# A change to a kernel

A Trainium2 kernel in raw Bass. Each change is traced through the code before it is run; then its result is given, and at the end why.

## The inputs

From the reference program:

~~~python
D_MODEL = 1024
BATCH = 1
SEQ = 512
DEPTH = 1
HEAD_DIM = 64
N_ATTN_HEADS = 8
N_DELTA_HEADS = 8
ATTN_WIDTH = N_ATTN_HEADS * HEAD_DIM
DELTA_WIDTH = N_DELTA_HEADS * HEAD_DIM
MIX_WIDTH = ATTN_WIDTH + DELTA_WIDTH
DILATED_BRANCHES = ((128, 1), (512, 4), (2048, 16))
PAD_UNIT = 2048
N_BUCKETS = 32
MAX_DISTANCE = 2048
CONV_WIDTH = 4
CHUNK = 64
D_FF = (8 * D_MODEL + 3 * 256 - 1) // (3 * 256) * 256
IN_WIDTH = 3 * ATTN_WIDTH + 4 * DELTA_WIDTH + 2 * N_DELTA_HEADS
EPS = 1e-6
NEG_INF = -1e30
DEPTH_2 = 2
A_HEADS = 4
A_DK = 128
A_DV = 128
A_WIDTH = A_HEADS * A_DV
B_HEADS = 4
B_DK = 64
B_DV = 128
B_QK = B_HEADS * B_DK
B_WIDTH = B_HEADS * B_DV
C_HEADS = 4
C_DK = 64
C_DV = 128
C_QK = C_HEADS * C_DK
C_WIDTH = C_HEADS * C_DV
GLA_RANK = 16
GLA_TAU = 16.0
N_BRANCH = 3
N_IN = 5 * A_WIDTH + 2 * B_QK + 2 * B_WIDTH + 2 * C_QK + 2 * C_WIDTH + 2 * GLA_RANK + N_BRANCH * D_MODEL
D_FF_2 = ((8 * D_MODEL + 3 * 256 - 1) // (3 * 256)) * 256
ROPE_BASE = 10000.0
def setup_inputs(seed=0):
    out = dict(first_inputs(seed))
    for name, value in second_inputs(seed + 1).items():
        if name != "x":
            out[name + "_2"] = value
    return out
def setup_inputs(seed=0):
    import zlib
    import numpy as np
    out = dict(_drawn_inputs(seed))
    spreads = {}
    factors = {}
    for name, (base, spread) in spreads.items():
        noise = np.random.default_rng([zlib.crc32(name.encode()), seed]).standard_normal(out[name].shape)
        drawn = base * np.exp(spread * noise) if base else spread * noise
        out[name] = __import__('jax').numpy.asarray(drawn.astype(out[name].dtype))
    for name, factor in factors.items():
        out[name] = (out[name] * factor).astype(out[name].dtype)
    return out
~~~

## The kernel

This version passes the check below. Parts that the changes do not touch are left out, as marked.

~~~python
import math
from contextlib import ExitStack
import numpy as np
import concourse.bass as bass
from concourse import mybir
F32 = mybir.dt.float32
F32R = mybir.dt.float32r
U8 = mybir.dt.uint8
ALU = mybir.AluOpType
ACT = mybir.ActivationFunctionType
P = 128
S = 512
D = 1024
KD = D // P
# ... lines 15 to 41 left out
def plan():
# ... lines 43 to 53 left out
    def job(kind, layer, i, every=2):
        whole = kind != "down" or i % 3 == 2
        chunk = whole and (kind == "down" or sum(x[0] == "job" for x in steps + [("job",)]) % every == 0)
        if chunk and (kind, i) in LAST_OUT:
            ada_chunk()
        steps.append(("job", kind, layer, i))
        if chunk and (kind, i) not in LAST_OUT:
            ada_chunk()
    def mix(kind, layer, i, fill=(), ahead=0):
# ... lines 63 to 72 left out
    def ffn(layer):
        for f in range(11):
            job("gate", layer, f)
# ... lines 76 to 94 left out
    for i, kind in enumerate(IN1):
# ... lines 96 to 98 left out
        job(kind, 0, i, every=2 if kind == "conv" else 1)
# ... lines 100 to 110 left out
    for L in range(1, LAYERS2 + 1):
        steps.append(("norm", 2 * L))
        for x, kind in enumerate(("aqf", "abg", "av")):
# ... lines 114 to 124 left out
        for c in range(4):
            job("pa", L, c)
        for kind in ("bq", "bk", "bv"):
# ... lines 128 to 132 left out
        for kind, c in (("gb", 2), ("pb", 0), ("pb", 1), ("cq", 0), ("ck", 0), ("cl", 0)):
# ... lines 134 to 137 left out
        mix("c", L, 0, (("pb", 2), ("gb", 3), ("pb", 3)))
# ... lines 139 to 143 left out
        for c in range(4):
            job("pc", L, c)
# ... lines 146 to 156 left out
GATE_AT = {"a": [24, 26, 38, 40, 42, 44, 46, 48], "b": [38, 42, 54, 56, 32, 34, 32, 34],
           "c": [48, 50, 38, 42, 46, 88, 32, 34]}
TOKEN_MAJOR = {"va", "av", "bv", "cv"}
def source(kind, layer, i):
    w = "" if layer == 0 else "_2"
    l2 = max(layer - 1, 0)
    if kind in ("qa", "ka", "va", "conv", "zd"):
# ... lines 164 to 168 left out
    if kind in ("aqf", "abg"):
        return "w_in_2", l2, 0, 8, tuple(SPLIT2["a" + x] + P * i for x in kind[1:]), CW
    if kind in SPLIT2:
        return "w_in_2", l2, 0, 8, (SPLIT2[kind] + CW * i,), CW
    if kind in ("pa", "pb", "pc"):
# ... lines 174 to 176 left out
    if kind in ("gate", "up"):
# ... lines 178 to 184 left out
def jobs_of(steps):
# ... lines 186 to 188 left out
    for n, s in enumerate(steps):
# ... lines 190 to 205 left out
        _, kind, layer, i = s
        j.kind, j.layer, j.i = kind, layer, i
# ... lines 208 to 214 left out
        j.act0, j.dve0 = act, dve
        if j.last:
            bank += 1
            if kind in ("up", "pa", "pb", "pc", "wout", "down"):
# ... lines 219 to 237 left out
STEPS, FILLED = plan()
EMBEDDED = {n for x in FILLED.values() for n, _ in x}
LOADS, JOBS, PRODUCTS, FREED, WTOTAL = jobs_of(STEPS)
# ... lines 241 to 293 left out
def program(nc, wstream, x_in, params_in, relb_in, walpha_in, cond_in, const_in, out):
    ctx = ExitStack()
    with ctx:
# ... lines 297 to 385 left out
        macc = arena("macc", 16, [KD, S])
# ... lines 387 to 419 left out
        gate_at = {kb: arena(f"gate_at_{kb}", kb, [S]) for kb in sorted({x for v in GATE_AT.values() for x in v})}
# ... lines 421 to 442 left out
        names = """ba_turned ba_in table params_in const_in ones_set raw0 raw1 raw2 w_rounded w_split gemm_done ada_mac
            c_table act_evac dve_evac cact_ready lb_max lb_exp lb_dve bias_ps bias_rows
# ... lines 445 to 452 left out
            c_in c_logit c_act c_dve c_lanes m_add m_high m_low""".split()
# ... lines 454 to 495 left out
        for st in STEPS:
# ... lines 497 to 506 left out
        for st in STEPS:
# ... lines 508 to 516 left out
        def adds_before(n):
            return sum(2 for x in STEPS[:n] if x[0] == "job" and x[1] in ("pa", "pb", "pc"))
# ... lines 519 to 533 left out
        HALVED = [JOBS[n].w for n, x in enumerate(STEPS) if x[0] == "job" and (x[1], x[3]) in (("wout", 3), ("down", 11))]
        def after_short(n):
            if n in EMBEDDED or STEPS[n][1] not in ("pa", "pc"):
# ... lines 537 to 539 left out
        def forgets(st):
            return sum(1 for x in STEPS[:STEPS.index(st) + 1] if x[:2] == ("mix", "a"))
        FIRST = {m: r_ for r_, m in EARLY.items()}
        SECOND = {next(m for m in range(m_ + 1, len(STEPS)) if STEPS[m][0] == "job"): r_ for m_, r_ in FIRST.items()}
        BANK_OF = {JOBS[n].bank: n for n, x in enumerate(STEPS) if x[0] == "job" and JOBS[n].last}
        def unscaled(r):
            return (U0H, U0L) if r == 0 else (UH, UL) if r % 2 else (HH, HL)
        def all_read(r):
            return next(JOBS[m].w for m, x in enumerate(STEPS) if x[:2] == ("job", "down") and x[2] == ffns(r) - 1
                        and x[3] == 0) if r % 2 == 0 else JOBS[STEPS.index(("job", "wout", r // 2, 0))].w
        def segment(t):
            return slice(SEG[t % 4], SEG[t % 4] + P * (t % 4 + 1))
        def tile_count(r, k):
            js = [JOBS[m] for m in range(NORM_STEP[r]) if m in JOBS and JOBS[m].kind in ("wout", "down")
                  and JOBS[m].last][-4:]
            return js[k // 2].dve - 1 + k % 2 if js else 0
        def mod_ready_count(layer, group):
            for m, x in enumerate(STEPS):
                if x[:3] == ("mod", layer, group):
                    return JOBS[m].dve
# ... lines 560 to 576 left out
        OUT1 = STEPS.index(("job", "wout", 0, 1))
        def evacuated(*job):
            return JOBS[STEPS.index(("job",) + job)].act
        ATTENTION = STEPS.index(("attn", 0))
# ... lines 581 to 622 left out
                nxt += 1
            for dst, src in (const("ident", ident[:, :]), const("sibling", sibling[:, :, :].rearrange("p l j -> p (l j)")),
                             const("blockones", blockones[:, :]), const("upto", upto[:, :]),
                             const("choose", choose[:, :])):
                sp.dma_start(dst, src).then_inc(s["const_in"], 16)
            while nxt < len(LOADS):
                load(nxt)
                nxt += 1
            for c in range(4):
                sp.wait_ge(s["out_ready"], 2 * c + 2)
                sp.dma_start(out[:, 2 * c:2 * c + 2, :], ost[:, 2 * c:2 * c + 2, :]).then_inc(s["out_stored"], 16)
            sp.wait_ge(s["out_stored"], 64)
        @block.gpsimd
        def _(pool):
            pool.memset(ones[:, :], 1.0).then_inc(s["ones_set"], 1)
            pool.memset(eps[:, :], EPS).then_inc(s["ones_set"], 1)
            def bias():
                pool.wait_ge(s["bias_rows"], 2)
                pool.dma_start(bias_dram, bias_row[0:8, :]).then_inc(s["bias_stored"], 16)
            def toeplitz(h):
                if h == 3:
                    pool.wait_ge(s["gemm_done"], gemm_before(ATTENTION))
                elif h > 3:
                    pool.wait_ge(s["a_biased"], 8 * (h // 2 - 1))
                pool.wait_ge(s["bias_stored"], 16)
                pool.wait_ge(s["gemm_done"], 1)
                skew = bass.AP(bias_dram.tensor, bias_dram.offset + h * TOEP + 1, [[1, P], [1, S]])
                pool.dma_start(toeps[h % 4], skew).then_inc(s[f"toep{h % 4}"], 16)
            def lane_products(u, st, g1, gt, q, QQ):
                pool.tensor_tensor(QQ[:, :, :], bc(q, [0, 2], [1, S]), g1[:, :, :], ALU.mult
                                   ).then_inc(s["lanes"], 1)
                b = 1
                for k in range(7):
                    if k:
                        pool.wait_ge(s["lanes"], 8 * u + 1 + k)
                    dst, i0, i1 = tree_step(g1, gt, b)
                    pool.tensor_tensor(dst, i0, i1, ALU.mult).then_inc(s["lanes"], 1)
                    b *= 2
            for n, st in enumerate(STEPS):
                if st[0] == "square":
                    r, c = st[1:]
                    for k in range(2 * c, 2 * c + 2):
                        if k:
                            pool.wait_ge(s["n_square"], KD * r + k + 1)
                            if k == 1:
                                pool.wait_ge(s["n_rstd"], r)
                                pool.tensor_tensor(nadd[:, :], nsq[:, 0, :], nsq[:, 1, :], ALU.add
                                                   ).then_inc(s["n_add"], 1)
                            else:
                                pool.wait_ge(s["n_add"], 5 * (r - 1) + k - 1)
                                pool.tensor_tensor(nadd[:, :], nadd[:, :], nsq[:, k % 2, :], ALU.add
                                                   ).then_inc(s["n_add"], 1)
                if st[0] == "renorm" and st[1] < 2:
                    for k in range(4 * st[1], 4 * st[1] + 4):
                        if k:
                            pool.wait_ge(s["e_square"], k + 1)
                            if k > 1:
                                pool.wait_ge(s["e_add"], k - 1)
                            pool.tensor_tensor(eadd[:, :], esq[:, 0, :] if k == 1 else eadd[:, :], esq[:, k, :],
                                               ALU.add).then_inc(s["e_add"], 1)
                if st[0] == "length":
                    c = st[1]
                    pool.wait_ge(s["conv_silu"], 2 * c + 2)
                    if c >= 2:
                        pool.wait_ge(s["dn_sum"], c - 1)
                    pool.tensor_tensor(csq[:, c % 2, :, :], CO[:, 2 * c:2 * c + 2, :], CO[:, 2 * c:2 * c + 2, :],
                                       ALU.mult).then_inc(s["dn_sq"], 1)
                if st[0] == "start":
                    bias()
                    pool.wait_ge(s["bias_stored"], 16)
                    pool.wait_ge(s["const_in"], 16 * NCONST)
                    pool.tensor_copy(masks[:, :, :], sibling[:, :, :]).then_inc(s["ones_set"], 1)
                if st[0] == "conv" and st[1] == 0:
                    for h in range(3):
                        toeplitz(h)
                if st[:2] == ("job", "bq"):
                    pool.wait_ge(s["mixed"], heads_done(n))
                    pool.wait_ge(s["h_low"], heads_done(n))
                    for name, dst in (("gamma", bgam[:, :, :].rearrange("p h u -> p (h u)")),
                                      ("cos", brot[:, 0:S]), ("sin", brot[:, S:2 * S]),
# ... lines 703 to 708 stand in the diff
                    pool.dma_start(aw[0:32, :, :], walpha_in[st[2] - 1]).then_inc(s["c_in"], 16)
                if st == ("attn", 0):
                    toeplitz(3)
                if st[0] == "attn" and st[1] in (4, 8):
                    for h in range(st[1], st[1] + 2) if st[1] == 4 else range(6, 8):
                        toeplitz(h)
                if st == ("attn", 0):
                    pool.wait_ge(s["conv_step"], 48)
                    a, c = CONST["halves"]
                    pool.dma_start(halves[:, :, :].rearrange("p l j -> p (l j)"), const_in[:, a:a + c]
                                   ).then_inc(s["halves_in"], 16)
                if st[0] == "delta":
                    pool.wait_ge(s["a_turned"], 16)
                    pool.wait_ge(s["a_out"], 16)
                    pool.wait_ge(s["dg_pool"], 5)
                    pool.wait_ge(s["dg_cum"], 5)
                    pool.wait_ge(s["halves_in"], 16)
                    def growth(p):
                        if p:
                            pool.wait_ge(s["d_rows"], p)
                        pool.tensor_tensor(chunks(dGU[:, :]), half_mask(7), heads_of(3, p),
                                           ALU.mult).then_inc(s["d_gu"], 1)
                        if p:
                            pool.wait_ge(s["d_sub"], p)
                        pool.tensor_tensor(chunks(dNG[:, :]), half_mask(8), heads_of(4, p),
                                           ALU.add).then_inc(s["d_ng"], 1)
                    def mask(p, l):
                        t = dMT[:, l % 2, :] if l else dM0[:, :]
                        if l == 0:
                            pool.wait_ge(s["d_at"], p + 1)
                            if p:
                                pool.wait_ge(s["d_dt0"], p)
                        elif l <= 2:
                            if p:
                                pool.wait_ge(s["d_x"], 5 * p - (0 if l == 1 else 1))
                        else:
                            pool.wait_ge(s["d_x"], 5 * p + l - 2)
                        pool.tensor_tensor(chunks(t), chunks(dAT[p % 2][:, :]), half_mask(l), ALU.mult
                                           ).then_inc(s["d_m"], 1)
                    growth(0)
                    for l in range(3):
                        mask(0, l)
                    growth(1)
                    for p in range(4):
                        for l in range(3, 6):
                            mask(p, l)
                        if p < 3:
                            mask(p + 1, 0)
                            if p < 2:
                                growth(p + 2)
                            mask(p + 1, 1)
                            mask(p + 1, 2)
                if st[0] == "mix" and st[1] == "a":
                    layer, h = st[2:]
                    u, a = units[st], aslot[h % 2]
                    pool.wait_ge(s["prep"], 3 * forgets(st))
                    lane_products(u, st, a["G1"], a["GT"], a["q"][:, :], a["QQ"])
                if st[0] == "decay":
                    layer, pr = st[1:]
                    u = units["mix", "c", layer, pr]
                    cu = 2 * (layer - 1) + pr
                    pool.wait_ge(s["c_lanes"], 2 * cu + 2)
                    lane_products(u, st, cG1, cGT, cq[:, pr, :], cQQ)
        @block.scalar
        def _(act):
            A = act.activation
            ready = [0]
            def ready_ln():
                if ready[0]:
                    act.wait_ge(s["table"], ready[0])
                A(table_col[:, :], eps[:, :], ACT.Ln).then_inc(s["table"], 1)
                ready[0] += 1
            def split(wi):
                j = PRODUCTS[wi]
                act.wait_ge(raw_in[j.load % RAW], 16 * (j.load // RAW + 1))
                if wi > 1:
                    act.wait_ge(s["gemm_done"], wi - 1)
                A(WH[:, wi % 2, 0:j.size], raw[:, j.load % RAW, 0:j.size], ACT.Copy).then_inc(s["w_rounded"], 1)
            act.wait_ge(s["params_in"], 16)
            act.wait_ge(s["ones_set"], 2)
# ... lines 789 to 798 left out
            def squares(r, tiles):
                for k in tiles:
                    square(r, k)
                if 0 < r < FINAL:
                    for k in tiles:
# ... lines 804 to 807 left out
                        act.wait_ge(s["dve_evac"], tile_count(r, k))
                        unscaled_high(r, k)
            def shift_high(r):
# ... lines 811 to 813 left out
                else:
                    act.wait_ge(s["dve_evac"], mod_ready_count(layer, g))
# ... lines 816 to 819 left out
            def square(r, k):
                if r == DOUBLE:
                    return
                if True:
# ... lines 824 to 827 left out
                    else:
                        act.wait_ge(s["dve_evac"], tile_count(r, k))
# ... lines 830 to 834 left out
            def rstd(r):
                if r:
                    squares(r, LATE[r])
                if r:
                    if r in EARLY:
                        split(JOBS[EARLY[r]].w + 1)
# ... lines 841 to 845 left out
            def norm(n, r):
# ... lines 847 to 851 left out
                if NORM_MOD[r]:
# ... lines 853 to 855 left out
                    for k in range(KD):
                        if r and r % 2 == 0:
                            act.wait_ge(s["f_used"], 8 * (r // 2 - 1) + k + 1)
                        if k == 5 and r in EARLY:
                            act.wait_ge(s["gemm_done"], JOBS[EARLY[r]].w + 1)
# ... lines 861 to 866 left out
            def evacuate(n, j, kind, layer, i):
# ... lines 868 to 871 left out
                if n in FIRST:
# ... lines 873 to 880 left out
                    elif kind == "gate":
# ... lines 882 to 912 left out
                elif kind == "gate":
# ... lines 914 to 918 left out
                elif kind in ("aqf", "abg", "av"):
                    hd = heads_done(STEPS.index(("job", "aqf", layer, 0)) if kind == "av" else n)
# ... lines 921 to 935 left out
                elif kind in ("bq", "bk"):
                    act.wait_ge(s["m_add"], adds_before(n))
# ... lines 938 to 949 left out
                elif kind in ("cq", "ck"):
                    act.wait_ge(s["m_add"], adds_before(n))
# ... lines 952 to 966 left out
                elif kind in ("ga", "gb", "gc"):
                    if adds_before(n):
                        act.wait_ge(s["m_add"], adds_before(n))
# ... lines 970 to 972 left out
                    for m in range(2):
                        put(gate_at[GATE_AT[kind[1]][2 * i + m]][:, :], o[m][:, :], ACT.Sigmoid)
            def begin(n):
                if STEPS[n] == ("job", "wout", 0, 0):
                    return
                if JOBS[n].w + 1 < len(PRODUCTS) and n not in SECOND:
                    split(JOBS[n].w + (2 if n in FIRST else 1))
            def end(n):
                j = JOBS[n]
                _, kind, layer, i = STEPS[n]
                if j.last and kind not in ("wout", "down", "up", "pa", "pb", "pc"):
                    evacuate(n, j, kind, layer, i)
                if kind == "up":
                    f = 11 * layer + i
                    for m in range(2):
                        act.wait_ge(s["dve_evac"], j.dve0 + m + 1)
# ... lines 989 to 1019 left out
            def delta():
# ... lines 1021 to 1087 left out
                split(JOBS[OUT1].w)
# ... lines 1089 to 1152 left out
            def finish(st, heads_, hd, group):
# ... lines 1154 to 1157 left out
                if ADDS[0]:
                    act.wait_ge(s["m_add"], ADDS[0])
# ... lines 1160 to 1194 left out
            for n, st in enumerate(STEPS):
# ... lines 1196 to 1255 left out
                elif st[0] == "merge":
                    r = st[1] - 1
                    act.wait_ge(s["gemm_done"], JOBS[STEPS.index(("job", "gc", st[1], 3))].w + 1)
                    for k in range(2 * st[2], 2 * st[2] + 2):
                        act.wait_ge(s["m_add"], 24 * r + 16 + k + 1)
                        A(HH[:, k, :], macc[:, k, :], ACT.Copy).then_inc(s["m_high"], 1)
                elif st[0] == "mix":
# ... lines 1263 to 1280 left out
                    for level in range(10):
# ... lines 1282 to 1292 left out
                        if later and level == 1:
                            head_high(own, hd - 1, i - 1, gemm_before(STEPS.index(("mix", kind, layer, i - 1))))
# ... lines 1295 to 1299 left out
        def _(dve):
# ... lines 1301 to 1315 left out
            TT(small[:, 5, :], small[:, 2, :], small[:, 3, :], ALU.add).then_inc(s["lb_dve"], 1)
# ... lines 1317 to 1322 left out
            TT(small[:, 7, :], small[:, 2, :], small[:, 3, :], ALU.add).then_inc(s["lb_dve"], 1)
# ... lines 1324 to 1329 left out
            TS(rest[:, :, :], lbound[:, :, :], -1.0, 1.0, ALU.mult, ALU.add).then_inc(s["lb_dve"], 1)
            TT(gfin2[:, :], par("g_final", 0, 8), par("g_final", 0, 8), ALU.mult).then_inc(s["g_square"], 1)
            dve.wait_ge(s["g_square"], 1)
            TS(gfin2[:, :], gfin2[:, :], EPS, None, ALU.add).then_inc(s["g_square"], 1)
            def ada_chunk(j):
# ... lines 1335 to 1337 left out
                for t in range(2):
                    src = raw[:, j.load % RAW, D * t:D * (t + 1)]
                    k = 2 * c + t
                    dve.tensor_tensor_reduce(src, src, ctab[:, :], 1.0, 0.0, ALU.mult, ALU.add,
                                             mod[:, layer, g, k:k + 1]).then_inc(s["ada_mac"], 1)
            def squares(tiles):
                for k in tiles:
                    dve.wait_ge(s["dve_evac"], tile_count(DOUBLE, k))
# ... lines 1346 to 1352 left out
            def columns(r):
                name, at = NORM_G[r]
                if NORM_MOD[r]:
                    layer, g = NORM_MOD[r]
                    dve.wait_ge(s["dve_evac"], mod_ready_count(layer, g + 1))
                    if r > 1:
                        dve.wait_ge(s["n_scaled"], 8 * r)
                    STT(acol[:, :], mod[:, layer, g + 1, :], 1.0, par(name, at, 8), ALU.add, ALU.mult
# ... lines 1361 to 1370 left out
                    STT(L[:, k, :], xT[:, k, :], acol[:, k:k + 1], H[:, k, :].bitcast(F32), ALU.mult, ALU.subtract
                        ).then_inc(s["n_ulow"], 1)
                    if k == 0 and r:
                        shift_low(r)
            def shift_low(r):
                layer, g = NORM_MOD[r]
                dve.wait_ge(s["n_mod"], 2 * r + 1)
                TT(mod2[:, :, 1], mod[:, layer, g, :], mod2[:, :, 0].bitcast(F32), ALU.subtract
                   ).then_inc(s["n_mod"], 1)
            def post(n, r):
                f = JOBS[EARLY[r]]
                dve.wait_ge(s["gemm_done"], f.w + 1)
                dve.wait_ge(s["n_bias_ps"], r + 1)
                dve.tensor_copy(mbias[:, 0, :], bank[5][:, 2 * P:2 * P + 2]).then_inc(s["n_bias"], 1)
                dve.wait_ge(s["n_bias"], 2 * r + 1)
                TS(mbias[:, 1, :], mbias[:, 0, :], -1.0 if r else 0.125, None, ALU.mult).then_inc(s["n_bias"], 1)
                if f.kind == "aqf" and heads_done(n):
                    dve.wait_ge(s["mixed"], heads_done(n))
                for m in range(2):
                    t = SG[:, m, :] if f.kind == "gate" else qa[:, m, :] if f.kind == "qa" else aslot[0]["G1"][:, 1, :] if m else aslot[0]["q"][:, :]
                    TT(t, bank[2 * (f.bank % 2) + m][:, :], nr[:, :], ALU.mult).then_inc(s["n_post"], 1)
            def norm(n, r):
                if NORM_MOD[r]:
                    layer, g = NORM_MOD[r]
                if r == 0:
                    dve.wait_ge(s["dve_evac"], mod_ready_count(layer, g))
                    shift_low(0)
                    split(1)
                if r == DOUBLE:
                    squares(LATE[r])
                if r and r in EARLY:
                    unscaled_low(r, LATE[r])
                    split(JOBS[EARLY[r]].w + 1)
                dve.wait_ge(s["n_rstd"], r + 1)
                def low(k):
                    dve.wait_ge(s["n_high"], 8 * r + k + 1)
                    STT(HL[:, k, :], nt[:, k % 2, :], mod[:, layer, g, k:k + 1], HH[:, k, :].bitcast(F32),
                        ALU.add, ALU.subtract).then_inc(s["n_low"], 1)
                for k in range(KD):
                    if r == FINAL:
                        STT(ost[:, k, :], xT[:, k, :], par("g_out", k), nr[:, :], ALU.mult, ALU.mult
                            ).then_inc(s["out_ready"], 1)
                        continue
                    if k >= 2:
                        dve.wait_ge(s["n_low"], 8 * r + k - 1)
                    STT(nt[:, k % 2, :], xT[:, k, :], acol[:, k:k + 1], nr[:, :], ALU.mult, ALU.mult
                        ).then_inc(s["n_scaled"], 1)
                    if k:
                        low(k - 1)
                if NORM_MOD[r]:
                    low(KD - 1)
                if r in EARLY:
                    post(n, r)
            def evacuate(n, j, kind, layer, i):
                o = [bank[2 * (j.bank % 2) + m] for m in range(2)]
                if (kind, layer, i) == ("wout", 1, 0):
                    dve.wait_ge(s["renormed"], KD)
                for m in range(2):
                    if j.w in HALVED and m == 0:
                        dve.wait_ge(s["gemm_half"], HALVED.index(j.w) + 1)
                    else:
                        dve.wait_ge(s["gemm_done"], j.w + 1)
                    if kind in ("wout", "down"):
                        g = 2 if kind == "wout" else 5
                        k = 2 * (i if kind == "wout" else i // 3) + m
                        dve.wait_ge(s["dve_evac"], mod_ready_count(layer, g))
                        STT(xT[:, k, :], o[m][:, :], mod[:, layer, g, k:k + 1], xT[:, k, :],
                            ALU.mult, ALU.add).then_inc(s["dve_evac"], 1)
                    elif kind == "up":
                        dve.wait_ge(s["act_evac"], j.act0)
                        TT(SG[:, m, :], SG[:, m, :], o[m][:, :], ALU.mult).then_inc(s["dve_evac"], 1)
                    else:
                        gate = gate_at[GATE_AT[kind[1]][2 * i + m]]
                        dve.wait_ge(s["act_evac"], evacuated("g" + kind[1], layer, i))
                        TT(gate[:, :], gate[:, :], o[m][:, :], ALU.mult).then_inc(s["dve_evac"], 1)
                if kind == "up":
                    f = 11 * layer + i
                    for m in range(2):
                        dve.wait_ge(s["f_high"], 2 * f + m + 1)
                        TT(AL[:, 2 * i + m, :], SG[:, m, :], AH[:, 2 * i + m, :].bitcast(F32), ALU.subtract
# ... lines 1451 to 1469 stand in the diff
                dve.wait_ge(s["act_evac"], evacuated("abg", layer, h))
                dve.wait_ge(s["lb_dve"], 10)
                TS(a["G1"][:, :, :], a["G1"][:, :, :], om, lo, ALU.mult, ALU.add).then_inc(s["prep"], 1)
                TS(a["KK"][:, :, :], a["KK"][:, :, :], om, None, ALU.mult).then_inc(s["prep"], 1)
                dve.wait_ge(s["prep"], done + 1)
                TS(a["G1"][:, :, :], a["G1"][:, :, :], TINY, None, ALU.max).then_inc(s["prep"], 1)
            def begin(n):
                if STEPS[n] == ("job", "wout", 0, 0):
                    split(JOBS[OUT1].w, 1)
                    return
                if JOBS[n].w + 1 < len(PRODUCTS) and n not in SECOND:
                    split(JOBS[n].w + (2 if n in FIRST else 1))
            def end(n):
                j = JOBS[n]
                _, kind, layer, i = STEPS[n]
                if j.last and kind in ("wout", "down", "up", "pa", "pb", "pc"):
                    evacuate(n, j, kind, layer, i)
            def fill(st, slot):
                for n, part in parts(st, slot):
                    if part in (0, 2):
                        split(JOBS[n].w + 1, part // 2)
                for n in ended(st, slot):
                    end(n)
                for n, part in parts(st, slot - 2):
                    if part == PARTS - 1 and STEPS[n][1] == "abg":
                        forget(STEPS[n][2], STEPS[n][3])
            def attention(t):
                if t < 16:
                    p, i = divmod(t, 4)
                    dve.wait_ge(s["a_scores"], t + 1)
                    if t >= 4:
                        dve.wait_ge(s["a_turned"], t - 3)
                    for e in range(2):
                        h = 2 * p + e
                        if i == 0:
                            dve.wait_ge(toep_in[h % 4], 16 * (h // 4 + 1))
                        dve.tensor_tensor_reduce(Sx[:, e, segment(t)], bank[4 + 2 * (t % 2) + e][:, 0:P * (i + 1)],
                                                 backwards(toeps[h % 4], P * (i + 1)), 1.0, -3.0e38,
                                                 ALU.add, ALU.max, amax[:, t % 2, e:e + 1]
                                                 ).then_inc(s["a_biased"], 1)
                    dve.wait_ge(s["a_biased"], 2 * t + 2)
                    TS(anmax[:, t % 2, 0:2], amax[:, t % 2, 0:2], -1.0, None, ALU.mult).then_inc(s["a_nmax"], 1)
                g = t - 1
                if 0 <= g < 16:
                    dve.wait_ge(s["a_exp"], 2 * g + 2)
                    dve.reciprocal(arsum[:, g % 2, 0:2], asum[:, g % 2, 0:2]).then_inc(s["a_rsum"], 1)
                    dve.wait_ge(s["a_rsum"], g + 1)
                    for e in range(2):
                        TS(Sx[:, e, segment(g)], Sx[:, e, segment(g)], arsum[:, g % 2, e:e + 1], None, ALU.mult
                           ).then_inc(s["a_norm"], 1)
                if t >= 7 and t % 4 == 3:
                    pair = (t - 7) // 4
                    dve.wait_ge(s["a_high"], pair + 1)
                    TT(HL[:, pair, :], bank[2 + pair % 2][:, :], HH[:, pair, :].bitcast(F32), ALU.subtract
                       ).then_inc(s["a_low"], 1)
            def delta():
                dc = dcol
                dve.wait_ge(s["dg_cum"], 5)
                dve.wait_ge(s["dt_copy"], 8)
                dve.wait_ge(s["dg_pool"], 5)
                dve.wait_ge(s["a_out"], 16)
                dve.wait_ge(s["halves_in"], 16)
                def keyed(x, q):
                    return bank[7 - 2 * x][:, :].rearrange("p (n y i) -> p n y i", n=4, y=2)[:, :, 1 - q, :]
                def correct(q, n):
                    dve.wait_ge(s["d_ws"], 7 * q + n)
                    STT(dV[:, n % 2, :], bank[4][:, chunk(n % 4)], dc[:, 10, 4 * n + q:4 * n + q + 1], dU[:, chunk(n)],
                        ALU.mult, ALU.add).then_inc(s["d_vn"], 1)
                def state(q, n):
                    dve.wait_ge(s["d_sp"], 7 * q + n + 1)
                    ps = bank[4][:, chunk(4 + n % 4)]
                    if n == 0:
                        dve.tensor_copy(dS[:, 1, :], ps).then_inc(s["d_sn"], 1)
                    else:
                        dve.wait_ge(s["d_sn"], 7 * q + n)
                        STT(dS[:, (n + 1) % 2, :], dS[:, n % 2, :], dER[q % 3][:, 64 * n + 63:64 * n + 64], ps,
                            ALU.mult, ALU.add).then_inc(s["d_sn"], 1)
                def follow(q, i):
                    if q < 0:
                        return
# ... lines 1550 to 1650 left out
                for i in range(15):
# ... lines 1652 to 1654 left out
                    elif i == 6:
                        split(JOBS[OUT1].w, 0)
# ... lines 1657 to 1663 left out
            def gates(step):
# ... lines 1665 to 1667 left out
                if step == 0:
                    dve.wait_ge(s["dg_act"], 2)
                    TT(g4(1), ba[:, :, 4:8], bc(par("dt_bias", 0, 4), [0, 8], [1, 4]), ALU.add
                       ).then_inc(s["dg_pool"], 1)
                elif step == 2:
                    dve.wait_ge(s["dg_act"], 5)
                    STT(dc[:, 3, :], dc[:, 1, :], 0.0, dc[:, 2, :], ALU.max, ALU.add).then_inc(s["dg_pool"], 1)
# ... lines 1675 to 1729 left out
            def finish(st, heads_, hd, group, layer):
                branch = "abc".index(st[1])
                temps = TEMPS[st[1]]
                bi = b_before[st]
                for x, (e, y, gate) in enumerate(heads_):
# ... lines 1735 to 1737 left out
                    if group:
                        dve.wait_ge(s["h_mean"], bi + 1)
                        STT(tt, bank[5 + 2 * e][:, :], -1.0 / P, tt, ALU.mult, ALU.add).then_inc(s["h_cent"], 1)
                        fill(st, 5)
                        dve.wait_ge(s["h_sq"], hd + x + 1)
                        STT(tt, tt, col, gate, ALU.mult, ALU.mult).then_inc(s["h_t"], 1)
                    else:
                        dve.wait_ge(s["h_sq"], hd + x + 1)
                        STT(tt, bank[4 + 2 * e][:, :], col, gate, ALU.mult, ALU.mult).then_inc(s["h_t"], 1)
                if st[1] == "a" and st[3] < 3:
                    return
                for x, (e, y, gate) in enumerate(heads_):
# ... lines 1750 to 1753 left out
                for x, (e, y, gate) in enumerate(heads_):
                    dve.wait_ge(s["h_high"], hd + x + 1)
                    TT(YL[:, y, :], temps[x][2], YH[:, y, :].bitcast(F32), ALU.subtract).then_inc(s["h_low"], 1)
            CONV_EVAC = [JOBS[m].act for m, x in enumerate(STEPS) if x[:2] == ("job", "conv")]
            nrm = 0
            for n, st in enumerate(STEPS):
                if st[0] == "ada":
                    ada_chunk(JOBS[n])
                elif st[0] == "mod":
                    _, layer, g = st
                    j = JOBS[n]
                    dve.wait_ge(s["ada_mac"], 8 * (6 * layer + list(ADA_ORDER[layer]).index(g) + 1))
                    TT(mod[:, layer, g, :], mod[:, layer, g, :],
                       par("b_ada", 48 * layer + 8 * g, 8), ALU.add).then_inc(s["dve_evac"], 1)
# ... lines 1768 to 1810 left out
                elif st[0] == "conv" and st[1] < 6:
                    c = st[1]
                    for m in range(2):
                        t = 2 * c + m
                        dve.wait_ge(s["act_evac"], CONV_EVAC[c] - 1 + m)
                        for k in range(4):
# ... lines 1817 to 1820 left out
                            else:
                                dve.wait_ge(s["conv_step"], 8 * c + 4 * m + k)
                                STT(CO[:, t, :], src, wc, CO[:, t, :], ALU.mult, ALU.add
# ... lines 1824 to 1828 left out
                elif st[0] == "rotary":
                    r = st[1] - 1
                    dve.wait_ge(s["r_in"], 64 * (r + 1))
                    for x in range(4):
# ... lines 1833 to 1837 left out
                        TT(t, t, btmp[:, :], ALU.add).then_inc(s["r_t"], 1)
                        dve.wait_ge(s["r_t"], 12 * r + 3 * x + 3)
                elif st[0] == "merge":
                    r = st[1] - 1
                    for k in range(2 * st[2], 2 * st[2] + 2):
                        dve.wait_ge(s["m_high"], 8 * r + k + 1)
                        TT(HL[:, k, :], macc[:, k, :], HH[:, k, :].bitcast(F32), ALU.subtract
# ... lines 1845 to 1875 left out
        def _(pe):
            MM = pe.matmul
            def acquire(j):
                if j.bank >= 2:
# ... lines 1880 to 1882 left out
                    else:
                        pe.wait_ge(s["act_evac" if who == "act" else "dve_evac"], cnt)
# ... lines 1885 to 1893 left out
            def gemm(n, now=range(PARTS)):
                j = JOBS[n]
# ... lines 1896 to 1900 left out
                if kind in ("pa", "pb", "pc"):
# ... lines 1902 to 2015 left out
            def attention(t):
# ... lines 2017 to 2021 left out
                if 0 <= g < 16:
# ... lines 2023 to 2026 left out
                    else:
                        pe.wait_ge(s["act_evac"], JOBS[LAST_IN].act)
# ... lines 2029 to 2045 left out
            def delta():
# ... lines 2047 to 2127 left out
                wout = JOBS[STEPS.index(("job", "wout", 0, 0))]
# ... lines 2129 to 2291 left out
            for n, st in enumerate(STEPS):
# ... lines 2293 to 2333 left out
                elif st[0] == "job":
                    if st == ("job", "wout", 0, 0):
                        ahead = JOBS[OUT1]
# ... lines 2337 to 2345 left out
                    elif n == OUT1:
                        pe.wait_ge(s["w_split"], 2 * JOBS[n].w + 2)
# ... lines 2348 to 2354 left out
                elif st[0] == "rotary":
                    r = st[1] - 1
                    js = [JOBS[m] for m in range(n) if STEPS[m][0] == "job" and STEPS[m][1] == "bk"]
# ... lines 2358 to 2404 left out
def layouts(inputs):
# ... lines 2406 to 2432 left out
    put("norm", np.concatenate([cols(np.stack([f(f"norm_{x}_g_2")[l] for x in "abc"])) for l in range(2)], 1))
# ... lines 2434 to 2457 left out
~~~

## The check

Each version is built for the chip and then run in the instruction-level simulator with its race detector on. The run must end, and the outputs must be finite and agree with the reference within bounds. A version can fail by a data race, a semaphore race, a deadlock, NaN or inf, wrong values, a read of memory that it has not written, or a refusal by the build. The simulator fills memory that was never written with NaN and refuses most reads of bytes that still belong to an earlier tile.

## Change 1, to the kernel above

~~~diff
--- before.py
+++ after.py
@@ -703,6 +703,18 @@
                                       ("perm", brot[:, 2 * S:2 * S + P])):
                         a, c = CONST[name]
                         pool.dma_start(dst, const_in[:, a:a + c]).then_inc(s["r_in"], 16)
+                if st[0] == "job" and st[1] in ("pa", "pb"):
+                    r = st[2] - 1
+                    for m in range(2):
+                        k = 2 * st[3] + m
+                        gate = gate_at[GATE_AT[st[1][1]][k]]
+                        pool.wait_ge(s["dve_evac"], JOBS[n].dve0 + m + 1)
+                        if st[1] == "pa":
+                            pool.tensor_copy(macc[:, k, :], gate[:, :]).then_inc(s["m_add"], 1)
+                        else:
+                            pool.wait_ge(s["m_add"], 24 * r + k + 1)
+                            pool.tensor_tensor(macc[:, k, :], macc[:, k, :], gate[:, :], ALU.add).then_inc(s["m_add"], 1)
+                    pool.wait_ge(s["m_add"], 24 * r + 8 * (st[1] == "pb") + 2 * st[3] + 2)
                 if st[:2] == ("job", "cq"):
                     pool.wait_ge(s["mixed"], heads_done(n))
                     pool.wait_ge(s["h_low"], heads_done(n))
@@ -1451,19 +1463,15 @@
                            ).then_inc(s["f_low"], 1)
                 if after_short(n):
                     begin(after_short(n))
-                if kind in ("pa", "pb", "pc"):
-                    x = "abc".index(kind[1])
+                if kind == "pc":
                     r = layer - 1
                     for m in range(2):
                         k = 2 * i + m
-                        gate = gate_at[GATE_AT[kind[1]][k]]
                         dve.wait_ge(s["dve_evac"], j.dve0 + m + 1)
-                        if x == 0:
-                            dve.tensor_copy(macc[:, k, :], gate[:, :]).then_inc(s["m_add"], 1)
-                        else:
-                            dve.wait_ge(s["m_add"], 24 * r + 8 * (x - 1) + k + 1)
-                            TT(macc[:, k, :], macc[:, k, :], gate[:, :], ALU.add).then_inc(s["m_add"], 1)
-                    dve.wait_ge(s["m_add"], 24 * r + 8 * x + 2 * i + 2)
+                        dve.wait_ge(s["m_add"], 24 * r + 16)
+                        TT(macc[:, k, :], macc[:, k, :], gate_at[GATE_AT["c"][k]][:, :], ALU.add
+                           ).then_inc(s["m_add"], 1)
+                    dve.wait_ge(s["m_add"], 24 * r + 16 + 2 * i + 2)
             def forget(layer, h):
                 a, done = aslot[h % 2], 3 * (forgets(("mix", "a", layer, h)) - 1)
                 lo, om = (t[:, layer - 1, h:h + 1] for t in (lbound, rest))
~~~

### Trace

**Step 1. The hunks.**
Hunk 1 (gpsimd, inside `for n, st in enumerate(STEPS)`): for each "pa" or "pb" job it adds a wait on `dve_evac`, a `tensor_copy` or `tensor_tensor` from `gate_at[...]` into `macc[:, k, :]`, increments of `m_add`, and a closing wait on `m_add`.
Hunk 2 (vector, `evacuate`): the branch shrinks from pa/pb/pc to pc. It waits `m_add >= 24r+16`, adds `gate_at["c"]` into `macc`, and ends with a wait on 24r+16+2i+2.

**Step 2. Legality of the new operands.**
`macc` and `gate_at` come from `arena(...)`. `gate_at` is written by an ACT Sigmoid and a DVE multiply, and `macc` was a DVE sum. Could either be PSUM, which GpSimd may not touch? The PSUM operands in this code are `bank[...]`, and the Pool lines name none. Other arena-style SBUF buffers already see Pool `tensor_tensor` and `tensor_copy` with the same ALU names. `pool.tensor_copy(macc[:, k, :], gate[:, :])` is [128, 512] to [128, 512]. Legal. In GpSimd's partition split each core reads only partitions it wrote itself, so there is no cross-core hazard here, and waits on completion exist anyway.

**Step 3. Does Pool wait for the right gate value?**
DVE: `TT(gate, gate, o[m], ALU.mult).then_inc(s["dve_evac"], 1)` for m = 0, 1. Pool: `pool.wait_ge(s["dve_evac"], JOBS[n].dve0 + m + 1)`. The removed DVE wait was `j.dve0 + m + 1` with the same `j`. For pa 0, m=0 the value is dve0+1, the first multiply of that job; m=1 gives dve0+2. The increment sits on the producing instruction, so it marks completion. The wait matches.

**Step 4. Counts of `m_add`, layer 1 (r=0).**
Pool, pa 0: increments to 1, 2, closing wait 0+0+0+2 = 2. pa 3: k=6, 7, to 8, closing wait 8.
pb 0: k=0 waits 1, k=1 waits 2, both already met; increments to 9, 10; closing wait 8+0+2 = 10. pb 3: k=7 waits 8, increments to 16, closing wait 16.
DVE, pc 0: waits 16, increments to 17, 18, closing wait 18. pc 3 ends at 24.
Layer 2 (r=1): pa 0 ends at 26, pb 3 at 40, pc 0 waits 40. The totals agree with `adds_before`, two per job.

**Step 5. Two engines now increment one semaphore. Can a wait be met by the wrong increments?**
pc's increments come only after 24r+16, so they follow every Pool increment of that layer. Next layer's Pool increments follow `dve_evac` of that layer's pa multiply, which DVE issues after its own wait on 24r+24. So the two sets never overlap. The merge wait `24 * r + 16 + k + 1` can only be met by pc. This closes the semaphore-race question.

**Step 6. `macc` and `gate_at` overlap. Does the move break it?**
`macc` is at 16 KiB with 8 × 2 KiB, so it covers 16 to 32. `GATE_AT["a"]` begins 24, 26: gate a[0] is the space of `macc[4]`, gate a[1] that of `macc[5]`.
pa 0 copies 24 to 16 and 26 to 18. pa 2 writes `macc[4]` at 24. In between stand the closing waits of pa 0 (2) and pa 1 (4) on Pool itself, so the reads of 24 and 26 have finished. DVE's last writes to 24 and 26 were the multiplies that pa 0 waited for.
Slots 38 and up lie outside `macc`, and b's 32 and 34 begin at its end. No clash.

**Step 7. The removed DVE wait. Does DVE now overwrite a gate that Pool still reads?**
Formerly DVE held itself until its adds were complete. After pa, the printed next DVE work on the b buffers is rotary, `dve.wait_ge(s["r_in"], 64 * (r + 1))`. Those four DMAs (4 × 16 = 64 per layer) are issued by Pool at "bq", after the pa closing waits in Pool order. Rotary is thus behind every pa copy.
ACT's evacuations of bq, bk, cq and ck, and the gate Sigmoids, wait `m_add >= adds_before(n)`, which still counts finished reads whoever made them.
For pb, the buffers of c are filled by ACT after those same waits (12 at cq, counting pa's 8 and pb 0 and 1). `after_short` issues only a split, and `split` deals with weight buffers.
The DVE temporaries in `finish` for c follow `h_sq`. ACT's finish has `act.wait_ge(s["m_add"], ADDS[0])`, but the value of `ADDS[0]` and the addresses of `TEMPS` are left out. No overlap shows in print.

**Step 8. Readers of `macc`'s space before pa.**
Might an earlier tenant still be in use when Pool writes 16 to 32? Pool starts after a DVE multiply that waited `gemm_done` of pa, whose operands are branch a's outputs. DVE's YL subtraction, ACT's YH and the PE products for those heads stand before it. The old tenants are finished through that chain.
In layer 2, layer 1's `macc` readers are the merge: ACT's copy raises `m_high`, DVE waits for it and itself reads `macc`, and both are far ahead of the next pa.

**Step 9. Deadlock through Pool's program order.**
Pool follows STEPS order, while pb 2, gb 3 and pb 3 are filled inside `mix("c", L, 0, ...)`.
gb 2 and gb 3 both use 32 and 34 (`GATE_AT["b"][4:8]`), so ACT's Sigmoid for gb 3 waits `m_add >= 8+6 = 14`, now given by Pool's pb 2. Pool's pb 2 waits only for the DVE multiply. That multiply needs the pb 2 product and the gb 2 Sigmoid, both earlier. No cycle among these three.
Would Pool be stopped at pb 2 while the mix itself needs a Pool result? The mix needs `lane_products` from the "decay" step. If decay for pair 0 stood behind pb 2 in STEPS, Pool would wait for a multiply inside a mix that waits for Pool. The bodies of `mix` and lines 134 to 137 are left out, so the place of decay is not seen. Decay is a step of its own with `c_lanes` as input, available after "cl", which precedes the mix call.
Decay for pair 1 shares `cG1`, `cGT` and `cQQ` with pair 0, so it belongs after pair 0's use.

**Step 10. Other Pool work delayed by the new waits.**
pa jobs are appended plainly after branch a's heads, and the bq DMAs follow them. Mix b shows no Pool work besides those. At cq, Pool waits `mixed` and `h_low` for heads done before it, which pb 0 and pb 1 already require through their operands. "square" steps come with later norms. Nothing printed needs Pool output ahead of these waits.

**Step 11. Weighing.**
Counts, values, aliasing and the handover between engines all close. The riskiest new access is Pool's read of the a-gates without DVE holding back. It closes with the Pool closing wait before the bq DMAs together with `dve.wait_ge(s["r_in"], 64 * (r + 1))`. The remaining doubts are a deadlock if decay stands behind the embedded pb jobs, and after it a race with an unprinted DVE temporary. The forecast is a pass.

Verdict before the run: it passes the check (chance of passing: 73 in 100).

### Result

The version passed the check. It also gave the right result on a Trainium2 chip.

## Why change 1 passed

A near version failed with a data race:

~~~text
RaceCondition: Single-core race (core 0)
WRITE(macc_125) without proper synchronization with prior op READ(gate_at_24_171) which is Pool instruction #104, but this WRITE is only synchronized with Pool instructions through #103.
Prior Instruction I-1044 :  PL TensorCopy wait:S[dve_evac]>=48 out=[dt.float32@macc_125_set:[[4096, 128], [1, 512]]] in=[dt.float32@gate_at_24_171_set:[[512, 128], [1, 512]]]  update:S[m_add]++1
Current Instruction I-1052 :  PL TensorCopy wait:S[dve_evac]>=53 out=[dt.float32@macc_125_set+2048:[[4096, 128], [1, 512]]] in=[dt.float32@gate_at_42_177_set:[[512, 128], [1, 512]]]  update:S[m_add]++1
~~~

From that version to this one:

~~~diff
--- before.py
+++ after.py
@@ -715,4 +715,5 @@
                             pool.wait_ge(s["m_add"], 24 * r + k + 1)
                             pool.tensor_tensor(macc[:, k, :], macc[:, k, :], gate[:, :], ALU.add).then_inc(s["m_add"], 1)
+                    pool.wait_ge(s["m_add"], 24 * r + 8 * (st[1] == "pb") + 2 * st[3] + 2)
                 if st[:2] == ("job", "cq"):
                     pool.wait_ge(s["mixed"], heads_done(n))
~~~

The easiest place to break is the shared space of `macc` and the gates. `arena("macc", 16, [KD, S])` covers 16 to 32, and `GATE_AT["a"]` starts `24, 26`, so the gate read for k=0 lies where `macc[:, 4, :]` is written and the gate for k=1 where `macc[:, 5, :]` is written. The copies for k=4 and k=5 come two jobs later on the same Pool queue, and Pool order alone does not count as completion.

The line that keeps it right is `pool.wait_ge(s["m_add"], 24 * r + 8 * (st[1] == "pb") + 2 * st[3] + 2)`: after pa 0 Pool waits for 2, after pa 1 for 4, so both reads are complete before k=4 is written.

The near version lacks exactly this line. Its message names the pair: I-1044 reads `gate_at_24` (the k=0 copy, `wait:S[dve_evac]>=48`), and I-1052 reads `gate_at_42`, index 4 of the list counted from 0, so it is the k=4 write, with no `m_add` wait between. The printed `+2048` agrees when read in elements, as the pattern's partition step 4096 = 8 × 512 is: 2048 = 4 × 512, the start of `macc[:, 4, :]`.

The DVE side holds because pc waits `24 * r + 16`, after all of Pool's sixteen increments.

The trace in hindsight. Step 6 decided it: it found gates at 24 and 26 inside `macc` and closed them with Pool's own waits of 2 and 4, the line whose absence fails in the near version. Its numbers recount correctly, as do step 4's 2, 8, 10, 16, 18, 24, 26 and 40.

Step 2 is false in "each core reads only partitions it wrote itself" as to the gates: DVE wrote those, and only `macc` is Pool's own; the `dve_evac` wait orders them.

Steps 7, 8 and 9 rested partly on left-out lines: `ADDS[0]`, `TEMPS`, earlier tenants and the place of "decay". The pass settles the deadlock doubt and shows no race there in the simulator; the chip's right result agrees.

To carry over. When accumulation moves to the Pool queue and its destination overlaps the buffers it reads, check that a Pool wait that shows the read complete (here on its own completion semaphore `m_add`) or an explicit drain stands between each such read and the later Pool write into that space.
